# A change to a kernel

A Trainium2 kernel in Tile. Each change is traced through the code before it is run; then its result is given, and at the end why.

## The inputs

From the reference program:

~~~python
D_MODEL = 1024
BATCH = 1
SEQ = 512
DEPTH = 1
CTX_LEN = 256
GRID_W = 64
W_R = 1280
H_R = 5
BW = W_R // H_R
LRU_C = 8.0
CONV_R = 4
CONV_R_LEFT = 2
W_G = 1024
H_G = 8
GC = W_G // H_G
CHUNK = 128
D_FF = 2816
N_MOD = 6
EPS = 1e-6
OFF_RX = 0
OFF_RG = OFF_RX + W_R
OFF_U = OFF_RG + W_R
OFF_V = OFF_U + W_G
OFF_GR = OFF_V + W_G
OFF_GG = OFF_GR + D_MODEL
N_IN = OFF_GG + D_MODEL
kernel_name = "hybrid_rglru_gmlp_convffn_diffusion_block"
_first_inputs = setup_inputs
_narrow_inputs = setup_inputs
~~~

The reference program's inputs, by name, type and shape:

~~~text
x: float32 [1, 512, 1024]
c: float32 [1, 1024]
ctx: float32 [1, 256, 1024]
c_ctx: float32 [1024]
w_mod: float32 [1, 1024, 6144]
b_mod: float32 [1, 6144]
g_norm1: float32 [1, 1024]
w_in: float32 [1, 1024, 6656]
conv_w: float32 [1, 4, 1280]
conv_b: float32 [1, 1280]
lru_lam: float32 [1, 2, 1280]
lru_wa: float32 [1, 2, 5, 256, 256]
lru_ba: float32 [1, 2, 1280]
lru_wx: float32 [1, 2, 5, 256, 256]
lru_bx: float32 [1, 2, 1280]
g_v: float32 [1, 1024]
w_s: float32 [1, 8, 128, 128]
b_s: float32 [1, 128, 8]
w_pr: float32 [1, 1280, 1024]
w_pg: float32 [1, 1024, 1024]
w_out: float32 [1, 1024, 1024]
g_norm2: float32 [1, 1024]
w_up: float32 [1, 1024, 5632]
ffn_conv_w: float32 [1, 3, 3, 2816]
ffn_conv_b: float32 [1, 2816]
w_down: float32 [1, 2816, 1024]
g_final: float32 [1024]
~~~

## The kernel

This version passes the check below. Parts that the changes do not touch are left out, as marked.

~~~python
from contextlib import ExitStack
from itertools import count
import numpy as np
import concourse.bass as bass
import concourse.tile as tile
from concourse import mybir
from concourse.masks import make_identity
from concourse._compat import with_exitstack
F32 = mybir.dt.float32
F32R = mybir.dt.float32r
AF = mybir.ActivationFunctionType
ALU = mybir.AluOpType
PSUM = bass.MemoryType.PSUM
P = 128
D = 1024
T = 512
TC = 256
TT = T + TC
KD = D // P
W_R = 1280
NR = W_R // P
NH = 5
NG = 8
D_FF = 2816
NF = D_FF // P
GRID_W = 64
ROWS = T // GRID_W
EPS = 1e-6
BLK = 1024
NFIRST = 2
GR_AT = {4: (2, 3), 5: (4, 5, 6, 7)}
LEAD = 1
WARM = 24
CTX_AT = 3
STAGES = ((0, 12), (12, 22))
_cols = {}
_n = 0
for _name, _w in (
    ("bmod", 48), ("g1", 8), ("g2", 8), ("convw", 40), ("convb", 10),
    ("lam", 20), ("ba", 20), ("bx", 20), ("gv", 8), ("ffw", NF * 9), ("ffb", NF),
):
    _cols[_name] = _n
    _n += _w
NS = _n
class Weights:
    def __init__(self, tc, raw, hl, ahead):
        self.tc, nc = tc, tc.nc
        self.nc, self.raw, self.hl, self.ahead = nc, raw, hl, ahead
        self.boost = 0
        self.behind = self.last = None
        self.chain = None
        self.units = []
        self.blocks = []
        self.loaded = 0
        self.split = 0
        self.taken = 0
        self.tiles = {}
    def queued(self, dma):
        if self.chain is not None:
            if self.last is not None:
                self.chain(dma, self.last)
            self.last = dma
    def add(self, src, sizes, on_pool=False, extra=False):
        u = len(self.units)
        self.units.append((src, sum(sizes)))
        at = 0
        for n in sizes:
            self.blocks.append((u, at, n, on_pool, extra))
            at += n
    def load(self, u):
        while self.loaded <= u:
            src, n = self.units[self.loaded]
            t = self.raw.tile([P, 2 * BLK], F32, tag="raw", name=f"raw{self.loaded}")
            self.queued(self.nc.sync.dma_start(t[:, :n], src))
            self.tiles[self.loaded] = t
            self.loaded += 1
        return self.tiles[u]
    def prepare(self, upto):
        nc = self.nc
        while self.split <= min(upto, len(self.blocks) - 1):
            u, at, n, on_pool, extra = self.blocks[self.split]
            r = self.load(u)[:, at : at + n]
            hl = self.extra if extra else self.hl
            h = hl.tile([P, n], F32R, tag="wh", name=f"wh{self.split}")
            l = hl.tile([P, n], F32R, tag="wl", name=f"wl{self.split}")
            cast = nc.scalar.copy(h[:, :n], r)
            if self.behind is not None:
                self.behind(cast)
            eng = nc.gpsimd if on_pool else nc.vector
            eng.tensor_tensor(l[:, :n], r, h[:, :n].bitcast(F32), op=ALU.subtract)
            self.tiles["b", self.split] = (h, l)
            self.split += 1
    def take(self, ahead=None):
        i = self.taken
        self.taken += 1
        with self.tc.high_priority(offset=self.boost):
            self.prepare(i + (self.ahead if ahead is None else ahead))
        return self.tiles.pop(("b", i))
@with_exitstack
def hybrid_block(ctx: ExitStack, tc: tile.TileContext, a: dict, out: bass.AP):
    nc = tc.nc
    def pool(name, bufs=1, side="left"):
        return tc.tile_pool(name=name, bufs=bufs, side=side, reuse_waits="tile")
    def opened(name, bufs=1, side="left"):
        stack = ExitStack()
        return stack, stack.enter_context(pool(name, bufs, side))
# ... lines 107 to 109 left out
    ps = ctx.enter_context(tc.tile_pool(name="ps", bufs=6, space=PSUM))
    psx = ctx.enter_context(tc.tile_pool(name="psx", bufs=1, space=PSUM))
    auxs = count()
    def after(ins, other):
        tc.add_manual_dep(ins.ins, other.ins.name,
                          mybir.DependencyInfo(mybir.DependencyClass.NoSync, mybir.DependencyReason.DATA), reason="order")
        return ins
    def mm_tile(name):
        return ps.tile([P, T], F32, tag="mm", name=name)
    def aux_tile(name, slot=None):
        slot = next(auxs) % 2 if slot is None else slot
        return psx.tile([P, T], F32, tag=f"aux{slot}", name=name)
    def mm3(o, wh, wl, xh, xl, first, last):
        nc.tensor.matmul(o, wh, xh, start=first, stop=False)
        nc.tensor.matmul(o, wh, xl, start=False, stop=False)
        nc.tensor.matmul(o, wl, xh, start=False, stop=last)
    W = Weights(tc, wraw, whl, ahead=2)
    FW = (4 + NFIRST) * P
    for k in range(2):
        W.add(a["w_first"][0][:, k * FW : (k + 1) * FW], [FW], extra=True)
    for i in range(1, 4):
        W.add(a["w_first"][i], [FW] * 2, extra=True)
    def add_tiles(name, j, n=BLK, **kw):
        W.add(a[name][j], [n, n], **kw)
    for h in range(1, NH + 1):
# ... lines 135 to 143 left out
    for i in range(4):
        add_tiles("w_v", i)
    for i in range(5):
        add_tiles("w_pr", i)
    for jp in range(4):
        add_tiles("w_u", jp)
    for jp in range(4):
        add_tiles("w_gg", jp)
        add_tiles("w_pg", jp)
    for i in range(4):
        add_tiles("w_out", i)
    for i0, i1 in STAGES:
        for i in range(i0, i1):
            add_tiles("w_up", i, on_pool=i <= 1, extra=i == 0)
        for hf in range(2):
            for i in range(i0 // 2, i1 // 2):
                W.add(a["w_down"][hf, i], [BLK])
    sm = glob.tile([P, NS], F32, name="sm")
    def col(name, i, n=1):
        o = _cols[name] + i
        return sm[:, o : o + n]
    ident = glob.tile([P, P], F32, name="ident")
    make_identity(nc, ident)
    ones = glob.tile([P, P], F32, name="ones")
    nc.gpsimd.memset(ones, 1.0)
    cbx = glob.tile([P, D], F32, name="cbx")
    sc = glob.tile([P, KD], F32, name="sc")
    eps = glob.tile([P, 1], F32, name="eps")
    nc.gpsimd.memset(eps, EPS)
    inverse, roots = {}, {}
    def rstd_of(p, ss, tag, n=1, bias=None):
        r = p.tile([P, n], F32, tag=f"{tag}r", name=f"{tag}r", bufs=2)
        roots[tag] = nc.scalar.activation(r, ss, AF.Sqrt, scale=1.0 / D, bias=eps if bias is None else bias)
        inverse[tag] = nc.vector.reciprocal(r, r)
        return r
    def spread_rows(o, r, n):
        for t in range(n):
            mm = nc.tensor.matmul(o[:, t * P : (t + 1) * P], r[:, t : t + 1].to_broadcast([P, P]), ident,
                                  start=True, stop=True)
        return mm
    hxp, hx_pool = opened("hx")
    hxh = hx_pool.tile([P, KD, T], F32R, name="hxh")
    hxl = hx_pool.tile([P, KD, T], F32R, name="hxl")
    rxp, rx_pool = opened("rx", side="right")
    hch = rx_pool.tile([P, KD, TC], F32R, name="hch")
    hcl = rx_pool.tile([P, KD, TC], F32R, name="hcl")
    exp, W.extra = opened("whl1", bufs=KD, side="right")
    rx_ps, rg_ps = {}, {}
    with pool("pro", side="right") as pro:
        crow = pro.tile([2 * KD, P], F32, name="crow")
        W.chain = after
        W.queued(nc.sync.dma_start(crow, a["c_row"]))
        wms = {}
        def load_mod(k):
            wms[k] = pro.tile([P, 2, KD, P], F32, tag="wm", name=f"wm{k}", bufs=3)
            W.queued(nc.sync.dma_start(wms[k].rearrange("p s k c -> p (s k c)"), a["w_mod01"][k]))
        xin = pro.tile([P, KD, T], F32, name="xin")
        cin = pro.tile([P, KD, TC], F32, name="cin")
# ... lines 202 to 209 left out
        sig = pro.tile([2 * KD, P], F32, name="sig")
        nc.scalar.activation(sig, crow, AF.Sigmoid)
        rooted = nc.scalar.activation(pro.tile([2 * KD, 1], F32, name="root"), sig[:, 0:1], AF.Sqrt)
        nc.vector.tensor_tensor(sig, sig, crow, op=ALU.mult)
        c32 = pro.tile([P, KD, 32], F32, name="c32")
        nc.gpsimd.memset(c32, 0.0)
        warm = mm_tile("warm")
        ahead = None
        psc = mm_tile("psc")
        for n in range(WARM):
            if n == WARM // 4:
                ahead = after(nc.tensor.transpose(psc[:, : 2 * KD], sig, ident[: 2 * KD, : 2 * KD]), ahead)
            mm = nc.tensor.matmul(warm[:, :P], ident, ones, start=True, stop=True)
            ahead = after(mm, ahead) if ahead else mm
        nc.vector.tensor_copy(c32[:, :, 0:2], psc[:, : 2 * KD].rearrange("p (n k) -> p k n", n=2))
        copied = nc.vector.tensor_copy(sc, psc[:, :KD])
        sel = pro.tile([P, 2, 2], F32, name="sel")
        quarters = ident.rearrange("p (s h c) -> p s h c", s=2, h=2)
        nc.gpsimd.tensor_tensor(sel, quarters[:, :, 0, 0:2], quarters[:, :, 1, 0:2], op=ALU.add)
        bm1 = pro.tile([P, KD, 2], F32, name="bm1")
        mss = {}
        def mod_cols(k, behind):
            pm = aux_tile(f"pm{k}", 1)
            for kk in range(KD // 2):
                for s in range(2):
                    for h in range(2):
                        at = 64 * s + 32 * h
                        mm = nc.tensor.matmul(pm[at : at + 32, :P], c32[:, 4 * h + kk, :], wms[k][:, s, 4 * h + kk, :],
                                              start=kk == 0, stop=kk == KD // 2 - 1, tile_position=(0, at))
                        if kk == 0 and s == 0 and h == 0:
                            after(mm, behind)
            rows = pro.tile([P, P], F32, tag="mrow", name=f"mrow{k}", bufs=2)
            nc.scalar.copy(rows, pm[:, :P])
            nc.tensor.matmul(pm[:, P : P + 4], rows, sel.rearrange("p s n -> p (s n)"), start=True, stop=True)
            ms = mss[k] = pro.tile([P, 2, 2], F32, tag="ms", name=f"ms{k}", bufs=KD)
            nc.vector.tensor_tensor(ms, pm[:, P : P + 4].rearrange("p (s n) -> p n s", s=2),
                                    bm1[:, k].unsqueeze(1).to_broadcast([P, 2, 2]), op=ALU.add)
            nc.vector.tensor_scalar(ms[:, :, 1], ms[:, :, 1], col("g1", k), None, op0=ALU.mult)
        rb = pro.tile([P, TT], F32, name="rb")
        ones1 = ones[:, 0:1]
        def norm_sums(name, x, r0, n, gate=lambda ins, k: ins):
            sqs = pro.tile([P, r0], F32, name=f"sqs{name}")
            gate(nc.scalar.activation(sqs, x[:, 0, :], AF.Square), 0)
            for k in range(1, KD):
                q = pro.tile([P, T], F32, tag="sq", name=f"sq{name}{k}", bufs=3)[:, :r0]
                gate(nc.scalar.activation(q, x[:, k, :], AF.Square), k)
                add = nc.vector.tensor_tensor(sqs, sqs, q, op=ALU.add)
                if name == "x" and k == 1:
                    after(add, copied)
            pss = aux_tile(f"pss{name}", 0)
            for t in range(n):
                mm = nc.tensor.matmul(pss[:, t : t + 1], sqs[:, t * P : (t + 1) * P], ones1, start=True, stop=True)
            r = rstd_of(pro, pss[:, :n], f"n1{name}", n)
            prb = aux_tile(f"rb{name}", 0)[:, :r0]
            return prb, spread_rows(prb, r, n), mm
        prb, _, summed = norm_sums("x", xin, T, T // P, lambda ins, j: after(ins, rooted))
        hxs = [roots["n1x"]]
        W.behind = lambda cast: after(cast, hxs[-1])
        turned = inverse["n1x"]
        after(nc.vector.tensor_copy(bm1[:, :, 0], col("bmod", 0, KD)), turned)
        after(nc.vector.tensor_scalar(bm1[:, :, 1], col("bmod", KD, KD), 1.0, None, op0=ALU.add), turned)
        mod_cols(0, summed)
        gr_ps = {j: mm_tile(f"gr{j}") for j in range(NFIRST)}
        for j in range(2):
            rx_ps[j] = mm_tile(f"rx{j}")
            rg_ps[j] = mm_tile(f"rg{j}")
        starts = {}
        def products(k, wh, wl, outs):
            xs = ((hxh[:, k, :], hxl[:, k, :]), (hch[:, k, :], hcl[:, k, :]))
            for o, j, n in outs:
                c = slice(j * P, (j + 1) * P)
                for m, (w, x) in enumerate(((wh, xs[n][0]), (wh, xs[n][1]), (wl, xs[n][0]))):
                    first, last = k == 0 and m == 0, k == KD - 1 and m == 2
                    mm = nc.tensor.matmul(o, w[:, c], x, start=first and (n == 0 or j == 0), stop=last and (n == 0 or j == 1))
                    if (first or last) and n:
                        if j:
                            after(mm, shared)
                        shared = mm
                        if first and not j:
                            starts["c"] = mm
            return mm
        OUTS = [(rx_ps[j], j, 0) for j in range(2)] + [(rg_ps[j], 2 + j, 0) for j in range(2)]
        OUTS += [(gr_ps[j], 4 + j, 0) for j in range(NFIRST)]
        PARTS = ((xin, TC, TT, hxh, hxl), (cin, 0, TC, hch, hcl))
        def mod_h(k, n, spread=None):
            src, lo, hi, dh, dl = PARTS[n]
            x, sh = src[:, k, :], mss[k][:, n, 0:1]
            nc.vector.scalar_tensor_tensor(x, x, mss[k][:, n, 1:2], rb[:, lo:hi] if spread is None else spread,
                                           op0=ALU.mult, op1=ALU.mult)
            act = nc.scalar.activation(dh[:, k, :], x, AF.Identity, bias=sh)
            if n == 0:
                hxs.append(act)
            nc.vector.scalar_tensor_tensor(dl[:, k, :], x, sh, dh[:, k, :].bitcast(F32), op0=ALU.add, op1=ALU.subtract)
# ... lines 303 to 305 left out
        blks, ready = [], 0
        for k in range(KD):
# ... lines 308 to 317 left out
            if k == 0:
                W.queued(nc.sync.dma_start(cin.rearrange("p k t -> p (k t)"), a["ctx"]))
            mm = products(k, *blks[k], OUTS[:1])
            if k + 1 < KD:
                mod_cols(k + 1, mm)
                mod_h(k + 1, 0)
            last = products(k, *blks[k], OUTS[1:])
            if k == CTX_AT + 1:
                cprb, _, _ = norm_sums("c", cin, TC, TC // P, lambda ins, j: after(ins, hxs[CTX_AT + 1 + j // 4]))
                normed = nc.scalar.copy(rb[:, :TC], cprb)
            if k > CTX_AT + 1:
                for _ in range(3):
                    if ready < KD:
                        mod_h(ready, 1)
                        ready += 1
        rxc = aux_tile("rxc", 0)
        COUTS = [(rxc[:, j * TC : (j + 1) * TC], j, 1) for j in range(2)]
        for k in range(KD):
            products(k, *blks[k], COUTS)
        after(starts["c"], last)
        for j in range(2):
            rx_ps[j] = (rx_ps[j], COUTS[j][0])
        W.prepare(KD + 1)
        W.chain = W.behind = None
    exp.close()
    W.boost = 1000
    amp, am_pool = opened("am")
    am = am_pool.tile([P, KD, T], F32, name="am")
    for j, pg in gr_ps.items():
        gated = nc.scalar.activation(am[:, j, :], pg, AF.Sigmoid)
    with pool("cb") as cp:
        cs = cp.tile([P, D], F32, name="cs")
# ... lines 350 to 352 left out
    yr = yr_pool.tile([P, NR, T], F32, name="yr")
    def gemm(o, blk, xh, xl, nk=KD):
        wh, wl = blk
        for k in range(nk):
            c = slice(k * P, (k + 1) * P)
            mm3(o, wh[:, c], wl[:, c], xh[:, k, :], xl[:, k, :], k == 0, k == nk - 1)
    lam = col("lam", 0, 20)
    nsp8 = glob.tile([P, 20], F32, name="nsp8")
    sp4 = glob.tile([P, 20], F32, name="sp4")
    with pool("lamp") as lp:
        z = lp.tile([P, 20], F32, name="z")
        s = lp.tile([P, 20], F32, name="s")
        s2 = lp.tile([P, 20], F32, name="s2")
        q = lp.tile([P, 20], F32, name="q")
        after(nc.vector.scalar_tensor_tensor(z, lam, -1.0, lam, op0=ALU.mult, op1=ALU.max), inverse["n1c"])
        after(nc.scalar.activation(z, z, AF.Exp, scale=-1.0), gated)
# ... lines 369 to 380 left out
    lru = rxp.enter_context(pool("lru", side="right"))
    PADW = 2 + TC + 2 + T + 1
    CW = PADW - 3
    XO = TC + 2
    pads = []
    for i in range(2):
        t = lru.tile([P, PADW], F32, name=f"pad{i}")
# ... lines 388 to 392 left out
    def rx_head(h):
        if h > 0:
            for jj in range(2):
                j = 2 * h + jj
                blk = W.take()
                rx_ps[j] = (mm_tile(f"rx{j}"), mm_tile(f"rxc{j}")[:, :TC])
                gemm(rx_ps[j][0], blk, hxh, hxl)
                gemm(rx_ps[j][1], blk, hch, hcl)
        xr[h] = lru.tile([P, 2, TT], F32, tag="xr", name=f"xr{h}", bufs=2)
        xrh[h] = lru.tile([P, 2, TT], F32R, tag="xrh", name=f"xrh{h}")
        xrl[h] = lru.tile([P, 2, TT], F32R, tag="xrl", name=f"xrl{h}")
        for jj in range(2):
            j = 2 * h + jj
            px, pc = rx_ps.pop(j)
            pad = pads[jj]
            nc.scalar.copy(pad[:, 2 : 2 + TC], pc)
            nc.scalar.copy(pad[:, 4 + TC : 4 + TC + T], px)
            acc = lru.tile([P, CW], F32, tag="cacc", name=f"cacc{j}", bufs=1)
            nc.vector.tensor_scalar(acc, pad[:, 0:CW], col("convw", 4 * j), col("convb", j),
                                    op0=ALU.mult, op1=ALU.add)
            for k in (1, 2):
                nc.vector.scalar_tensor_tensor(acc, pad[:, k : k + CW], col("convw", 4 * j + k), acc,
                                               op0=ALU.mult, op1=ALU.add)
            for lo, n, at in ((0, TC, 0), (XO, T, TC)):
                nc.vector.scalar_tensor_tensor(xr[h][:, jj, at : at + n], pad[:, lo + 3 : lo + 3 + n],
                                               col("convw", 4 * j + 3), acc[:, lo : lo + n],
                                               op0=ALU.mult, op1=ALU.add)
            nc.scalar.copy(xrh[h][:, jj, :], xr[h][:, jj, :])
            nc.vector.tensor_tensor(xrl[h][:, jj, :], xr[h][:, jj, :], xrh[h][:, jj, :].bitcast(F32),
                                    op=ALU.subtract)
    def rg_head(h):
        for jj in range(2):
            j = 2 * h + jj
            if h > 0:
                rg_ps[j] = mm_tile(f"rg{j}")
                gemm(rg_ps[j], W.take(), hxh, hxl)
            rgs[j] = lru.tile([P, T], F32, tag="rg", name=f"rgs{j}", bufs=3)
            nc.scalar.activation(rgs[j], rg_ps.pop(j), AF.Gelu_apprx_tanh)
    def gates_head(h):
        r, i, av = {}, {}, {}
        for d in range(2):
            wh, wl = W.take()
            for jj in range(2):
# ... lines 436 to 438 left out
                r[u] = lru.tile([P, TT], F32, tag="r", name=f"r{h}{u}", bufs=4)
                i[u] = lru.tile([P, TT], F32, tag="i", name=f"i{h}{u}", bufs=4)
# ... lines 441 to 451 left out
        for u in range(4):
            ci = 10 * (u // 2) + 2 * h + u % 2
            av[u] = lru.tile([P, TT], F32, tag="a", name=f"a{h}{u}", bufs=4)
# ... lines 455 to 475 left out
    def merge_gate(j):
        pg = mm_tile(f"gr{j}")
        gemm(pg, W.take(), hxh, hxl)
        nc.scalar.activation(am[:, j, :], pg, AF.Sigmoid)
# ... lines 480 to 489 left out
    rxp.close()
    late = ctx.enter_context(pool("late", side="right"))
    m5 = late.tile([P, D], F32, name="m5")
    nc.gpsimd.dma_start(m5, a["rows"][0])
    mcol = late.tile([P, 3, KD], F32, name="mcol")
    vp, v_pool = opened("v", side="right")
    vg = v_pool.tile([P, 4, D], F32, name="vg")
    yhp, yh_pool = opened("yrhl", side="right")
    yrh = yh_pool.tile([P, NR, T], F32R, name="yrh")
    yrl = yh_pool.tile([P, NR, T], F32R, name="yrl")
    for hf in range(2):
        pv = [mm_tile(f"v{hf}{t}") for t in range(4)]
        for kb in range(4):
            wh, wl = W.take()
            for t in range(4):
                for q in range(2):
# ... lines 506 to 510 left out
    for j in range(0, NR, 2):
        nc.scalar.copy(yrh[:, j : j + 2, :], yr[:, j : j + 2, :])
        nc.vector.tensor_tensor(yrl[:, j : j + 2, :], yr[:, j : j + 2, :], yrh[:, j : j + 2, :].bitcast(F32),
                                op=ALU.subtract)
    yrp.close()
    mop, mo_pool = opened("mod")
    for t in range(4):
        junk = mo_pool.tile([P, D], F32, tag="junk", name=f"vj{t}")
        ss = mo_pool.tile([P, 1], F32, tag="vss", name=f"vss{t}", bufs=2)
        nc.scalar.activation(junk, vg[:, t, :], AF.Square, accum_out=ss)
        r = rstd_of(mo_pool, ss, "nv")
        nc.vector.tensor_scalar(vg[:, t, :], vg[:, t, :], r, None, op0=ALU.mult)
    macc = []
    def mod_step(n, k, p):
        wm = p.tile([P, D], F32, tag="wmod", name=f"wmod{n}{k}", bufs=2)
        nc.gpsimd.dma_start(wm, a["w_mod25"][n - 2, k])
        if n < 5:
            m = mcol[:, n - 2, k : k + 1]
            nc.vector.scalar_tensor_tensor(wm, wm, 1.0, cbx, op0=ALU.mult, op1=ALU.mult, accum_out=m)
            if k == KD - 1:
                m = mcol[:, n - 2, :]
                nc.vector.tensor_tensor(m, m, col("bmod", 8 * n, KD), op=ALU.add)
                if n == 4:
                    nc.vector.scalar_tensor_tensor(m, m, 1.0, col("g2", 0, KD), op0=ALU.add, op1=ALU.mult)
        elif k == 0:
            macc.append(late.tile([P, D], F32, name="macc"))
            nc.vector.tensor_scalar(macc[0], wm, sc[:, k : k + 1], None, op0=ALU.mult)
        else:
            nc.vector.scalar_tensor_tensor(macc[0], wm, sc[:, k : k + 1], macc[0], op0=ALU.mult, op1=ALU.add)
    def mod_rows5():
        for hf in range(2):
            c = slice(hf * T, (hf + 1) * T)
            pb = aux_tile(f"mb{hf}")
            nc.tensor.matmul(pb, ones, macc[0][:, c], start=True, stop=True)
            nc.vector.tensor_tensor(m5[:, c], m5[:, c], pb, op=ALU.add)
# ... lines 546 to 560 left out
    mgh = mg_pool.tile([P, KD, T], F32R, name="mgh")
    mgl = mg_pool.tile([P, KD, T], F32R, name="mgl")
    ygp, yg_pool = opened("yg", side="right")
    ygh = yg_pool.tile([P, KD, T], F32R, name="ygh")
    ygl = yg_pool.tile([P, KD, T], F32R, name="ygl")
    with pool("sp") as sp:
        wst = sp.tile([P, NG, P], F32, name="wst")
        nc.gpsimd.dma_start(wst, a["w_st"])
        bsb = sp.tile([P, NG, P], F32, name="bsb")
        nc.gpsimd.dma_start(bsb, a["b_sb"])
        for j in range(NG):
            pu = mm_tile(f"u{j}")
            gemm(pu, W.take(), hxh, hxl)
            ug = sp.tile([P, T], F32, tag="ug", name=f"ug{j}", bufs=2)
            nc.scalar.activation(ug, pu, AF.Gelu_apprx_tanh)
            pz = mm_tile(f"s{j}")
            for n in range(4):
                nc.tensor.matmul(pz[:, n * P : (n + 1) * P], vg[:, n, j * P : (j + 1) * P], wst[:, j, :],
                                 start=True, stop=True)
            s = sp.tile([P, 4, P], F32, tag="s", name=f"s{j}s", bufs=2)
            for n in range(4):
                nc.vector.scalar_tensor_tensor(s[:, n, :], pz[:, n * P : (n + 1) * P], col("gv", j), bsb[:, j, :],
                                               op0=ALU.mult, op1=ALU.add)
            nc.vector.tensor_tensor(ug, ug, s.rearrange("p n c -> p (n c)"), op=ALU.mult)
            nc.scalar.copy(ygh[:, j, :], ug)
            nc.vector.tensor_tensor(ygl[:, j, :], ug, ygh[:, j, :].bitcast(F32), op=ALU.subtract)
            mod_step(4, j, sp)
    with pool("gg") as gg:
        for jp in range(4):
            gr = {}
            for jj in range(2):
                j = 2 * jp + jj
                pg = mm_tile(f"gg{j}")
                gemm(pg, W.take(), hxh, hxl)
                gr[jj] = gg.tile([P, T], F32, tag="gate", name=f"gg{j}s", bufs=4)
                nc.scalar.activation(gr[jj], pg, AF.Sigmoid)
            for jj in range(2):
                j = 2 * jp + jj
                pp = mm_tile(f"pg{j}")
                gemm(pp, W.take(), ygh, ygl)
                nc.vector.tensor_tensor(gr[jj], pp, gr[jj], op=ALU.mult)
                nc.vector.tensor_tensor(gr[jj], gr[jj], am[:, j, :], op=ALU.add)
                nc.scalar.copy(mgh[:, j, :], gr[jj])
                nc.vector.tensor_tensor(mgl[:, j, :], gr[jj], mgh[:, j, :].bitcast(F32), op=ALU.subtract)
                mod_step(5, j, gg)
    ygp.close()
    amp.close()
    hxp.close()
    x1p = ctx.enter_context(pool("x1"))
    x1c = x1p.tile([P, KD, T], F32, name="x1c")
    for i in range(4):
        nc.gpsimd.dma_start(x1c[:, 2 * i : 2 * i + 2, :].rearrange("p k t -> p (k t)"), a["xc"][i])
    x1 = x1p.tile([P, 4, D], F32, name="x1")
    gfb = x1p.tile([P, D], F32, name="gfb")
    nc.gpsimd.dma_start(gfb, a["rows"][1])
    h2_pool = ctx.enter_context(pool("h2"))
    h2h = h2_pool.tile([P, KD, T], F32R, name="h2h")
    h2l = h2_pool.tile([P, KD, T], F32R, name="h2l")
    def gemm_part(o, blk, xh, xl, lo, hi, ks):
        wh, wl = blk
        for k in ks:
            c = slice(k * P, (k + 1) * P)
            mm3(o[:, lo:hi], wh[:, c], wl[:, c], xh[:, k, lo:hi], xl[:, k, lo:hi], k == 0, k == KD - 1)
    HALVES = ((0, T // 2), (T // 2, T))
    pu, blk = {}, {}
    exp, W.extra = opened("whl2", bufs=2, side="right")
    with pool("norm") as norm:
        nc.scalar.activation(norm.tile([P, 1], F32, name="warm"), ones[:, 0:1], AF.Sqrt)
        sqs = norm.tile([P, T], F32, name="sqs")
        def out_post(j, po, lo, hi):
            x = x1c[:, j, lo:hi]
            nc.vector.scalar_tensor_tensor(x, po[:, lo:hi], mcol[:, 0, j : j + 1], x, op0=ALU.mult, op1=ALU.add)
            if j == 0:
                nc.scalar.activation(sqs[:, lo:hi], x, AF.Square)
                return
            sq = norm.tile([P, T], F32, tag="sq", name=f"osq{j}{lo}", bufs=2)
            nc.scalar.activation(sq[:, lo:hi], x, AF.Square)
            nc.vector.tensor_tensor(sqs[:, lo:hi], sqs[:, lo:hi], sq[:, lo:hi], op=ALU.add)
        def norm2(lo, hi):
            n = (hi - lo) // P
            pss = aux_tile(f"qss{lo}")
            for t in range(n):
                nc.tensor.matmul(pss[:, t : t + 1], sqs[:, lo + t * P : lo + (t + 1) * P], ones[:, 0:1],
                                 start=True, stop=True)
            r = rstd_of(norm, pss[:, :n], "n2", n)
            prb = aux_tile(f"qrb{lo}")[:, : hi - lo]
            spread_rows(prb, r, n)
            rb = norm.tile([P, hi - lo], F32, tag="rb", name=f"rb2{lo}", bufs=2)
            nc.scalar.copy(rb, prb)
            for k in range(KD):
                h = norm.tile([P, hi - lo], F32, tag="h", name=f"h2{lo}{k}", bufs=4)
                sh = mcol[:, 1, k : k + 1]
                nc.vector.scalar_tensor_tensor(h, x1c[:, k, lo:hi], mcol[:, 2, k : k + 1], rb,
                                               op0=ALU.mult, op1=ALU.mult)
                nc.scalar.activation(h2h[:, k, lo:hi], h, AF.Identity, bias=sh)
                nc.vector.scalar_tensor_tensor(h2l[:, k, lo:hi], h, sh, h2h[:, k, lo:hi].bitcast(F32),
                                               op0=ALU.add, op1=ALU.subtract)
        SPLIT = 5
        for j in range(SPLIT):
            po = mm_tile(f"o{j}")
            gemm(po, W.take(), mgh, mgl)
            out_post(j, po, 0, T)
            if j == 1:
                mod_rows5()
        pos, blks = {}, {}
        for j in range(SPLIT, KD):
            pos[j] = mm_tile(f"o{j}")
            blks[j] = W.take()
        FIRST = ((0, 0), (0, 1), (1, 0), (1, 1))
        def out_half(lo, hi):
            for j in range(SPLIT, KD):
                gemm_part(pos[j], blks[j], mgh, mgl, lo, hi, range(KD))
                out_post(j, pos[j], lo, hi)
        def up_half(lo, hi, ks):
            for k in ks:
                for u in FIRST:
                    gemm_part(pu[u], blk[u], h2h, h2l, lo, hi, [k])
        out_half(*HALVES[0])
        norm2(*HALVES[0])
        out_half(*HALVES[1])
        for u in FIRST:
            pu[u] = mm_tile(f"up{u[0]}{u[1]}")
        for n, u in enumerate(FIRST):
            blk[u] = W.take(ahead=3 - n)
        up_half(*HALVES[0], range(KD // 2))
        norm2(*HALVES[1])
        up_half(*HALVES[0], range(KD // 2, KD))
        up_half(*HALVES[1], range(KD))
    exp.close()
    mgp.close()
    vp.close()
    def residual(t, hf, po, p, tag, lo=0, hi=T):
        c = slice(hf * T + lo, hf * T + hi)
        tmp = p.tile([P, T], F32, tag="res", name=f"res{tag}{t}{hf}{lo}", bufs=2)[:, lo:hi]
        nc.vector.tensor_tensor(tmp, po[:, : hi - lo], m5[:, c], op=ALU.mult)
        nc.vector.tensor_tensor(x1[:, t, c], x1[:, t, c], tmp, op=ALU.add)
    left = {}
    def sum_sq(t, c0, c1):
        junk = fw.tile([P, T], F32, tag="junk", name=f"fj{t}{c0}", bufs=2)
        ss = fw.tile([P, 1], F32, tag="ss", name=f"fss{t}{c0}", bufs=12)
        nc.scalar.activation(junk[:, : c1 - c0], x1[:, t, c0:c1], AF.Square, accum_out=ss)
        return ss
    def final_left(t):
        left[t] = sum_sq(t, 0, T)
        nc.vector.tensor_scalar(left[t], left[t], 1.0 / D, EPS, op0=ALU.mult, op1=ALU.add)
        nc.gpsimd.tensor_tensor(x1c[:, t, :], x1[:, t, :T], gfb[:, :T], op=ALU.mult)
    def final_right(t, cuts):
        sums = [sum_sq(t, T + lo, T + hi) for lo, hi in cuts]
        for x in sums[:-1]:
            nc.vector.scalar_tensor_tensor(left[t], x, 1.0 / D, left[t], op0=ALU.mult, op1=ALU.add)
        r = rstd_of(fw, sums[-1], "n3", bias=left[t])
        rows = out[t * P : (t + 1) * P]
        a0, a1 = x1c[:, t, :], x1[:, t, T:]
        nc.scalar.activation(a0, a0, AF.Copy, scale=r)
        nc.sync.dma_start(rows[:, :T], a0)
        nc.vector.scalar_tensor_tensor(a1, a1, r, gfb[:, T:], op0=ALU.mult, op1=ALU.mult)
        nc.sync.dma_start(rows[:, T:], a1)
    def token_major(t):
        for hf in range(2):
            tp = aux_tile(f"tq{t}{hf}")
            for q in range(4):
                nc.tensor.transpose(tp[:, q * P : (q + 1) * P], x1c[:, 4 * hf + q, t * P : (t + 1) * P], ident)
            nc.scalar.copy(x1[:, t, hf * T : (hf + 1) * T], tp)
    fp, f_pool = opened("f", side="right")
    fw = ctx.enter_context(pool("ffn"))
    fs = {}
    def up_post(i, pg, pv):
        g3 = pg.rearrange("p (r c) -> p r c", c=GRID_W)
        acc = fw.tile([P, ROWS, GRID_W], F32, tag="acc", name=f"acc{i}", bufs=2)
        nc.scalar.activation(acc, g3, AF.Identity, scale=col("ffw", 9 * i + 4), bias=col("ffb", i))
        for q in (0, 1, 2, 3, 5, 6, 7, 8):
            dy, dx = q // 3 - 1, q % 3 - 1
            r0, r1 = max(0, -dy), ROWS - max(0, dy)
            c0, c1 = max(0, -dx), GRID_W - max(0, dx)
            o = acc[:, r0:r1, c0:c1]
            nc.vector.scalar_tensor_tensor(o, g3[:, r0 + dy : r1 + dy, c0 + dx : c1 + dx], col("ffw", 9 * i + q), o,
                                           op0=ALU.mult, op1=ALU.add)
        accf = acc.rearrange("p r c -> p (r c)")
        nc.scalar.activation(accf, accf, AF.Gelu_apprx_tanh)
        f = fw.tile([P, T], F32, tag="f", name=f"f{i}", bufs=2)
        nc.vector.tensor_tensor(f, accf, pv, op=ALU.mult)
        fh = f_pool.tile([P, T], F32R, tag="fh", name=f"fh{i}", bufs=14)
        fl = f_pool.tile([P, T], F32R, tag="fl", name=f"fl{i}", bufs=14)
        nc.scalar.copy(fh, f)
        nc.vector.tensor_tensor(fl, f, fh.bitcast(F32), op=ALU.subtract)
        fs[i] = (fh, fl)
    def down_mm(o, t, blk, k0, nk, first, last, lo=0, hi=T):
        wh, wl = blk
        for q in range(nk):
            fh, fl = fs[k0 + q]
            xs, ws = slice(t * P, (t + 1) * P), slice(q * T + lo, q * T + hi)
            mm3(o[:, : hi - lo], fh[:, xs], fl[:, xs], wh[:, ws], wl[:, ws], first and q == 0, last and q == nk - 1)
# ... lines 753 to 788 left out
_SHAPES_OUT = (1, T, D)
# ... lines 790 to 805 left out
    wm = np.asarray(v["w_mod"][0])
# ... lines 807 to 809 left out
    def stat(w, nk):
        w = np.asarray(w)
        return w.reshape(nk, P, -1, P).transpose(2, 1, 0, 3)
    def pairs(w, nk=KD):
        s = stat(w, nk)
        return f(s.reshape(s.shape[0] // 2, 2, P, nk * P).transpose(0, 2, 1, 3).reshape(-1, P, 2 * nk * P))
    def mov(w):
        w = np.asarray(w).reshape(-1, 4, P, 2, T)
        return f(w.transpose(3, 0, 2, 1, 4).reshape(-1, P, 4 * T))
    wi = np.asarray(v["w_in"][0])
    orx, org, ou, ov, ogr, ogg = 0, W_R, 2 * W_R, 2 * W_R + D, 2 * W_R + 2 * D, 2 * W_R + 3 * D
    first = np.concatenate([wi[:, orx : orx + 256], wi[:, org : org + 256], wi[:, ogr : ogr + NFIRST * P]], axis=1)
# ... lines 822 to 829 left out
    lru = np.stack([np.asarray(v["lru_wa"][0]), np.asarray(v["lru_wx"][0])])
# ... lines 831 to 842 left out
def kernel(**inputs):
# ... lines 844 to 847 left out
    for name, arr in _layout(inputs).items():
        arrays[f"in_{name}"] = arr
        aps[name] = nc.dram_tensor(f"in_{name}", arr.shape, F32, kind="ExternalInput").ap()
    out = nc.dram_tensor("out_0", (T, D), F32, kind="ExternalOutput").ap()
# ... lines 852 to 856 left out
~~~

## The check

Each version is built for the chip and then run in the instruction-level simulator with its race detector on. The run must end, and the outputs must be finite and agree with the reference within bounds. A version can fail by a data race, a semaphore race, a deadlock, NaN or inf, wrong values, a read of memory that it has not written, or a refusal by the build. The simulator fills memory that was never written with NaN and refuses most reads of bytes that still belong to an earlier tile. Tile gives a tile its slot at its first write; tiles of one tag take their slots in the order in which the code first writes them, while other ready work may be reordered; a deadlock over slots is found when the kernel is built. The race detector takes semaphore waits and drains, with what follows from them, as order. Queue order serves between TensorE's matmuls and transposes, except in the row-tile case below; on another engine it does not order a compute instruction's write after an earlier compute instruction's read, whatever the distance. It also counts as data races, when nothing orders them, two engines on one PSUM bank and 32-partition quadrant, reads included; two matmuls from different row tiles of one tiling mode into one bank and quadrant; and two Pool instructions in which different Q7 cores both read or both write the same 16 partitions, the cores being counted from each operand's start partition. A wait on an engine's compute instruction covers its earlier compute instructions. Most reads of SBUF or PSUM bytes last written under another tensor's name are refused, padding included.

## Change 1, to the kernel above

~~~diff
--- before.py
+++ after.py
@@ -30,7 +30,7 @@
 NFIRST = 2
 GR_AT = {4: (2, 3), 5: (4, 5, 6, 7)}
 LEAD = 1
-WARM = 24
+WARM = 15
 CTX_AT = 3
 STAGES = ((0, 12), (12, 22))
 _cols = {}
@@ -81,8 +81,9 @@
             u, at, n, on_pool, extra = self.blocks[self.split]
             r = self.load(u)[:, at : at + n]
             hl = self.extra if extra else self.hl
-            h = hl.tile([P, n], F32R, tag="wh", name=f"wh{self.split}")
-            l = hl.tile([P, n], F32R, tag="wl", name=f"wl{self.split}")
+            w = n if extra else BLK
+            h = hl.tile([P, w], F32R, tag="wh", name=f"wh{self.split}")
+            l = hl.tile([P, w], F32R, tag="wl", name=f"wl{self.split}")
             cast = nc.scalar.copy(h[:, :n], r)
             if self.behind is not None:
                 self.behind(cast)
@@ -154,7 +155,7 @@
         add_tiles("w_out", i)
     for i0, i1 in STAGES:
         for i in range(i0, i1):
-            add_tiles("w_up", i, on_pool=i <= 1, extra=i == 0)
+            add_tiles("w_up", i, extra=i <= 1)
         for hf in range(2):
             for i in range(i0 // 2, i1 // 2):
                 W.add(a["w_down"][hf, i], [BLK])
@@ -214,61 +215,97 @@
         c32 = pro.tile([P, KD, 32], F32, name="c32")
         nc.gpsimd.memset(c32, 0.0)
         warm = mm_tile("warm")
-        ahead = None
+        line = []
+        def in_line(mm):
+            if line:
+                after(mm, line[-1])
+            line.append(mm)
+            return mm
+        def idle(n):
+            for _ in range(n):
+                in_line(nc.tensor.matmul(warm[:, :P], ident, ones, start=True, stop=True))
         psc = mm_tile("psc")
-        for n in range(WARM):
-            if n == WARM // 4:
-                ahead = after(nc.tensor.transpose(psc[:, : 2 * KD], sig, ident[: 2 * KD, : 2 * KD]), ahead)
-            mm = nc.tensor.matmul(warm[:, :P], ident, ones, start=True, stop=True)
-            ahead = after(mm, ahead) if ahead else mm
+        idle(WARM // 3)
+        in_line(nc.tensor.transpose(psc[:, : 2 * KD], sig, ident[: 2 * KD, : 2 * KD]))
+        idle(WARM - WARM // 3)
         nc.vector.tensor_copy(c32[:, :, 0:2], psc[:, : 2 * KD].rearrange("p (n k) -> p k n", n=2))
         copied = nc.vector.tensor_copy(sc, psc[:, :KD])
         sel = pro.tile([P, 2, 2], F32, name="sel")
         quarters = ident.rearrange("p (s h c) -> p s h c", s=2, h=2)
         nc.gpsimd.tensor_tensor(sel, quarters[:, :, 0, 0:2], quarters[:, :, 1, 0:2], op=ALU.add)
-        bm1 = pro.tile([P, KD, 2], F32, name="bm1")
+        bm1 = pro.tile([P, KD], F32, name="bm1")
         mss = {}
-        def mod_cols(k, behind):
+        def mod_strips(k, order):
             pm = aux_tile(f"pm{k}", 1)
             for kk in range(KD // 2):
                 for s in range(2):
                     for h in range(2):
                         at = 64 * s + 32 * h
-                        mm = nc.tensor.matmul(pm[at : at + 32, :P], c32[:, 4 * h + kk, :], wms[k][:, s, 4 * h + kk, :],
-                                              start=kk == 0, stop=kk == KD // 2 - 1, tile_position=(0, at))
-                        if kk == 0 and s == 0 and h == 0:
-                            after(mm, behind)
+                        order(nc.tensor.matmul(pm[at : at + 32, :P], c32[:, 4 * h + kk, :], wms[k][:, s, 4 * h + kk, :],
+                                               start=kk == 0, stop=kk == KD // 2 - 1, tile_position=(0, at)))
             rows = pro.tile([P, P], F32, tag="mrow", name=f"mrow{k}", bufs=2)
-            nc.scalar.copy(rows, pm[:, :P])
-            nc.tensor.matmul(pm[:, P : P + 4], rows, sel.rearrange("p s n -> p (s n)"), start=True, stop=True)
+            return pm, rows, nc.scalar.copy(rows, pm[:, :P])
+        def mod_turn(k, pm, rows):
+            mm = nc.tensor.matmul(pm[:, P : P + 4], rows, sel.rearrange("p s n -> p (s n)"), start=True, stop=True)
             ms = mss[k] = pro.tile([P, 2, 2], F32, tag="ms", name=f"ms{k}", bufs=KD)
-            nc.vector.tensor_tensor(ms, pm[:, P : P + 4].rearrange("p (s n) -> p n s", s=2),
-                                    bm1[:, k].unsqueeze(1).to_broadcast([P, 2, 2]), op=ALU.add)
-            nc.vector.tensor_scalar(ms[:, :, 1], ms[:, :, 1], col("g1", k), None, op0=ALU.mult)
+            nc.vector.tensor_scalar(ms[:, :, 1], pm[:, P + 2 : P + 4], bm1[:, k : k + 1], col("g1", k),
+                                    op0=ALU.add, op1=ALU.mult)
+            nc.vector.tensor_scalar(ms[:, :, 0], pm[:, P : P + 2], col("bmod", k), None, op0=ALU.add)
+            return mm
+        def mod_cols(k, behind):
+            first = []
+            def order(mm):
+                if not first:
+                    after(mm, behind)
+                first.append(mm)
+            mod_turn(k, *mod_strips(k, order)[:2])
         rb = pro.tile([P, TT], F32, name="rb")
         ones1 = ones[:, 0:1]
-        def norm_sums(name, x, r0, n, gate=lambda ins, k: ins):
-            sqs = pro.tile([P, r0], F32, name=f"sqs{name}")
-            gate(nc.scalar.activation(sqs, x[:, 0, :], AF.Square), 0)
+        def norm_sums(name, x, r0, n):
+            sqs = pro.tile([P, T], F32, tag="sqs", name=f"sqs{name}")[:, :r0]
+            gate = lambda k: hxs[CTX_AT + 1 + k // 4]
+            after(nc.scalar.activation(sqs, x[:, 0, :], AF.Square), gate(0))
             for k in range(1, KD):
-                q = pro.tile([P, T], F32, tag="sq", name=f"sq{name}{k}", bufs=3)[:, :r0]
-                gate(nc.scalar.activation(q, x[:, k, :], AF.Square), k)
-                add = nc.vector.tensor_tensor(sqs, sqs, q, op=ALU.add)
-                if name == "x" and k == 1:
-                    after(add, copied)
+                q = pro.tile([P, T], F32, tag="sq", name=f"sq{name}{k}", bufs=4)[:, :r0]
+                after(nc.scalar.activation(q, x[:, k, :], AF.Square), gate(k))
+                nc.vector.tensor_tensor(sqs, sqs, q, op=ALU.add)
             pss = aux_tile(f"pss{name}", 0)
             for t in range(n):
-                mm = nc.tensor.matmul(pss[:, t : t + 1], sqs[:, t * P : (t + 1) * P], ones1, start=True, stop=True)
+                nc.tensor.matmul(pss[:, t : t + 1], sqs[:, t * P : (t + 1) * P], ones1, start=True, stop=True)
             r = rstd_of(pro, pss[:, :n], f"n1{name}", n)
             prb = aux_tile(f"rb{name}", 0)[:, :r0]
-            return prb, spread_rows(prb, r, n), mm
-        prb, _, summed = norm_sums("x", xin, T, T // P, lambda ins, j: after(ins, rooted))
-        hxs = [roots["n1x"]]
+            spread_rows(prb, r, n)
+            return prb
+        sqs = {0: pro.tile([P, T], F32, tag="sqs", name="sqx0")}
+        for k in range(1, KD):
+            sqs[k] = pro.tile([P, T], F32, tag="sq", name=f"sqx{k}", bufs=4)
+        for k in range(KD - 1):
+            after(nc.scalar.activation(sqs[k], xin[:, k, :], AF.Square), rooted)
+        for k in range(1, 4):
+            add = nc.vector.tensor_tensor(sqs[0], sqs[0], sqs[k], op=ALU.add)
+            if k == 1:
+                after(add, copied)
+        add = after(nc.vector.tensor_tensor(sqs[7], xin[:, 7, :], xin[:, 7, :], op=ALU.mult), add)
+        nc.vector.tensor_tensor(sqs[6], sqs[6], sqs[7], op=ALU.add)
+        pss = aux_tile("pssx", 0)
+        for k in (0, 4, 5, 6):
+            for t in range(4):
+                in_line(nc.tensor.matmul(pss[:, t : t + 1], sqs[k][:, t * P : (t + 1) * P], ones1,
+                                         start=k == 0 and t == 0, stop=k == 6 and t == 3))
+            if k != 6:
+                idle(1)
+        r = rstd_of(pro, pss[:, :4], "n1x", 4)
+        pm, rows, turn = mod_strips(0, in_line)
+        prb = aux_tile("rbx", 0)
+        for t in range(4):
+            in_line(nc.tensor.matmul(prb[:, t * P : (t + 1) * P], r[:, t : t + 1].to_broadcast([P, P]), ident,
+                                     start=True, stop=True))
+            if t == 1:
+                in_line(mod_turn(0, pm, rows))
+        idle(6)
+        hxs = [turn]
         W.behind = lambda cast: after(cast, hxs[-1])
-        turned = inverse["n1x"]
-        after(nc.vector.tensor_copy(bm1[:, :, 0], col("bmod", 0, KD)), turned)
-        after(nc.vector.tensor_scalar(bm1[:, :, 1], col("bmod", KD, KD), 1.0, None, op0=ALU.add), turned)
-        mod_cols(0, summed)
+        after(nc.vector.tensor_scalar(bm1, col("bmod", KD, KD), 1.0, None, op0=ALU.add), add)
         gr_ps = {j: mm_tile(f"gr{j}") for j in range(NFIRST)}
         for j in range(2):
             rx_ps[j] = mm_tile(f"rx{j}")
@@ -281,6 +318,8 @@
                 for m, (w, x) in enumerate(((wh, xs[n][0]), (wh, xs[n][1]), (wl, xs[n][0]))):
                     first, last = k == 0 and m == 0, k == KD - 1 and m == 2
                     mm = nc.tensor.matmul(o, w[:, c], x, start=first and (n == 0 or j == 0), stop=last and (n == 0 or j == 1))
+                    if first and not n:
+                        after(mm, line[-1])
                     if (first or last) and n:
                         if j:
                             after(mm, shared)
@@ -323,7 +362,7 @@
                 mod_h(k + 1, 0)
             last = products(k, *blks[k], OUTS[1:])
             if k == CTX_AT + 1:
-                cprb, _, _ = norm_sums("c", cin, TC, TC // P, lambda ins, j: after(ins, hxs[CTX_AT + 1 + j // 4]))
+                cprb = norm_sums("c", cin, TC, TC // P)
                 normed = nc.scalar.copy(rb[:, :TC], cprb)
             if k > CTX_AT + 1:
                 for _ in range(3):
@@ -407,7 +446,7 @@
             pad = pads[jj]
             nc.scalar.copy(pad[:, 2 : 2 + TC], pc)
             nc.scalar.copy(pad[:, 4 + TC : 4 + TC + T], px)
-            acc = lru.tile([P, CW], F32, tag="cacc", name=f"cacc{j}", bufs=1)
+            acc = lru.tile([P, 896], F32, tag="cacc", name=f"cacc{j}", bufs=1)[:, :CW]
             nc.vector.tensor_scalar(acc, pad[:, 0:CW], col("convw", 4 * j), col("convb", j),
                                     op0=ALU.mult, op1=ALU.add)
             for k in (1, 2):
@@ -491,7 +530,7 @@
     late = ctx.enter_context(pool("late", side="right"))
     m5 = late.tile([P, D], F32, name="m5")
     nc.gpsimd.dma_start(m5, a["rows"][0])
-    mcol = late.tile([P, 3, KD], F32, name="mcol")
+    mcol = late.tile([P, P // KD, KD], F32, name="mcol")
     vp, v_pool = opened("v", side="right")
     vg = v_pool.tile([P, 4, D], F32, name="vg")
     yhp, yh_pool = opened("yrhl", side="right")
@@ -521,8 +560,8 @@
         r = rstd_of(mo_pool, ss, "nv")
         nc.vector.tensor_scalar(vg[:, t, :], vg[:, t, :], r, None, op0=ALU.mult)
     macc = []
-    def mod_step(n, k, p):
-        wm = p.tile([P, D], F32, tag="wmod", name=f"wmod{n}{k}", bufs=2)
+    def mod_step(n, k, p, bufs=2):
+        wm = p.tile([P, D], F32, tag="wmod", name=f"wmod{n}{k}", bufs=bufs)
         nc.gpsimd.dma_start(wm, a["w_mod25"][n - 2, k])
         if n < 5:
             m = mcol[:, n - 2, k : k + 1]
@@ -578,13 +617,11 @@
                 nc.tensor.matmul(pz[:, n * P : (n + 1) * P], vg[:, n, j * P : (j + 1) * P], wst[:, j, :],
                                  start=True, stop=True)
             s = sp.tile([P, 4, P], F32, tag="s", name=f"s{j}s", bufs=2)
-            for n in range(4):
-                nc.vector.scalar_tensor_tensor(s[:, n, :], pz[:, n * P : (n + 1) * P], col("gv", j), bsb[:, j, :],
-                                               op0=ALU.mult, op1=ALU.add)
+            nc.vector.scalar_tensor_tensor(s, pz.rearrange("p (n c) -> p n c", n=4), col("gv", j),
+                                           bsb[:, j].unsqueeze(1).to_broadcast([P, 4, P]), op0=ALU.mult, op1=ALU.add)
             nc.vector.tensor_tensor(ug, ug, s.rearrange("p n c -> p (n c)"), op=ALU.mult)
             nc.scalar.copy(ygh[:, j, :], ug)
             nc.vector.tensor_tensor(ygl[:, j, :], ug, ygh[:, j, :].bitcast(F32), op=ALU.subtract)
-            mod_step(4, j, sp)
     with pool("gg") as gg:
         for jp in range(4):
             gr = {}
@@ -602,7 +639,8 @@
                 nc.vector.tensor_tensor(gr[jj], gr[jj], am[:, j, :], op=ALU.add)
                 nc.scalar.copy(mgh[:, j, :], gr[jj])
                 nc.vector.tensor_tensor(mgl[:, j, :], gr[jj], mgh[:, j, :].bitcast(F32), op=ALU.subtract)
-                mod_step(5, j, gg)
+                mod_step(4, j, gg, 3)
+                mod_step(5, j, gg, 3)
     ygp.close()
     amp.close()
     hxp.close()
@@ -610,7 +648,6 @@
     x1c = x1p.tile([P, KD, T], F32, name="x1c")
     for i in range(4):
         nc.gpsimd.dma_start(x1c[:, 2 * i : 2 * i + 2, :].rearrange("p k t -> p (k t)"), a["xc"][i])
-    x1 = x1p.tile([P, 4, D], F32, name="x1")
     gfb = x1p.tile([P, D], F32, name="gfb")
     nc.gpsimd.dma_start(gfb, a["rows"][1])
     h2_pool = ctx.enter_context(pool("h2"))
@@ -623,7 +660,7 @@
             mm3(o[:, lo:hi], wh[:, c], wl[:, c], xh[:, k, lo:hi], xl[:, k, lo:hi], k == 0, k == KD - 1)
     HALVES = ((0, T // 2), (T // 2, T))
     pu, blk = {}, {}
-    exp, W.extra = opened("whl2", bufs=2, side="right")
+    exp, W.extra = opened("whl2", bufs=4, side="right")
     with pool("norm") as norm:
         nc.scalar.activation(norm.tile([P, 1], F32, name="warm"), ones[:, 0:1], AF.Sqrt)
         sqs = norm.tile([P, T], F32, name="sqs")
@@ -636,7 +673,7 @@
             sq = norm.tile([P, T], F32, tag="sq", name=f"osq{j}{lo}", bufs=2)
             nc.scalar.activation(sq[:, lo:hi], x, AF.Square)
             nc.vector.tensor_tensor(sqs[:, lo:hi], sqs[:, lo:hi], sq[:, lo:hi], op=ALU.add)
-        def norm2(lo, hi):
+        def sums2(lo, hi):
             n = (hi - lo) // P
             pss = aux_tile(f"qss{lo}")
             for t in range(n):
@@ -647,12 +684,16 @@
             spread_rows(prb, r, n)
             rb = norm.tile([P, hi - lo], F32, tag="rb", name=f"rb2{lo}", bufs=2)
             nc.scalar.copy(rb, prb)
+            return rb
+        def norm2(rb, lo, hi):
             for k in range(KD):
                 h = norm.tile([P, hi - lo], F32, tag="h", name=f"h2{lo}{k}", bufs=4)
                 sh = mcol[:, 1, k : k + 1]
                 nc.vector.scalar_tensor_tensor(h, x1c[:, k, lo:hi], mcol[:, 2, k : k + 1], rb,
                                                op0=ALU.mult, op1=ALU.mult)
-                nc.scalar.activation(h2h[:, k, lo:hi], h, AF.Identity, bias=sh)
+                turned = nc.scalar.activation(h2h[:, k, lo:hi], h, AF.Identity, bias=sh)
+                if lo and k == KD // 2:
+                    W.behind = lambda cast: after(cast, turned)
                 nc.vector.scalar_tensor_tensor(h2l[:, k, lo:hi], h, sh, h2h[:, k, lo:hi].bitcast(F32),
                                                op0=ALU.add, op1=ALU.subtract)
         SPLIT = 5
@@ -665,7 +706,7 @@
         pos, blks = {}, {}
         for j in range(SPLIT, KD):
             pos[j] = mm_tile(f"o{j}")
-            blks[j] = W.take()
+            blks[j] = W.take(ahead=2 + j - SPLIT)
         FIRST = ((0, 0), (0, 1), (1, 0), (1, 1))
         def out_half(lo, hi):
             for j in range(SPLIT, KD):
@@ -676,15 +717,17 @@
                 for u in FIRST:
                     gemm_part(pu[u], blk[u], h2h, h2l, lo, hi, [k])
         out_half(*HALVES[0])
-        norm2(*HALVES[0])
+        rb = sums2(*HALVES[0])
         out_half(*HALVES[1])
+        norm2(rb, *HALVES[0])
         for u in FIRST:
             pu[u] = mm_tile(f"up{u[0]}{u[1]}")
         for n, u in enumerate(FIRST):
             blk[u] = W.take(ahead=3 - n)
-        up_half(*HALVES[0], range(KD // 2))
-        norm2(*HALVES[1])
-        up_half(*HALVES[0], range(KD // 2, KD))
+        up_half(*HALVES[0], range(3))
+        rb = sums2(*HALVES[1])
+        up_half(*HALVES[0], range(3, KD))
+        norm2(rb, *HALVES[1])
         up_half(*HALVES[1], range(KD))
     exp.close()
     mgp.close()
@@ -723,6 +766,7 @@
             nc.scalar.copy(x1[:, t, hf * T : (hf + 1) * T], tp)
     fp, f_pool = opened("f", side="right")
     fw = ctx.enter_context(pool("ffn"))
+    x1 = fw.tile([P, 4, D], F32, name="x1")
     fs = {}
     def up_post(i, pg, pv):
         g3 = pg.rearrange("p (r c) -> p r c", c=GRID_W)
~~~

### Trace

1. Hunks in order.
- `WARM` goes 24 → 15.
- `prepare` allocates `wh`/`wl` `BLK` wide unless `extra`.
- `w_up` blocks lose `on_pool`, and `extra` covers i 0 and 1.
- Prologue: warm-up matmuls chained through `line`; `bm1` becomes [P, KD]; `mod_cols` is split into `mod_strips` and `mod_turn`; `norm_sums` serves only the context; the x norm is written inline; the `bm1` write changes form and place.
- `products` gains an `after` on `line[-1]`; the `norm_sums("c", ...)` call changes.
- `cacc` becomes 896 wide, sliced to `CW`; `mcol` becomes [P, 16, 8].
- `mod_step` takes `bufs`; step 4 moves from `sp` to `gg` with 3 slots.
- The four operations into `s` become one.
- `x1` moves from `x1p` to `fw`; `whl2` goes from 2 to 4 slots.
- `norm2` is split into `sums2` and `norm2`, with `W.behind` set inside; the `ahead` values and the `up_half` order change.

2. `WARM`: 15 // 3 = 5 idle matmuls, then the transpose into `psc`, then 10 more. All go through `in_line`, so each hangs on the one before. `line` is empty only for the first. `warm` and `psc` are separate "mm" tiles, and `warm` is only overwritten. No cycle forms, since every edge points backwards.

3. `w = n if extra else BLK`: could a block be wider than 1024? The visible non-extra blocks use `BLK` or the default `n=BLK`. Lines 135 to 143 are left out and are not guessed at. Readers use slices of what `h[:, :n]` and `l[:, :n]` wrote. The slot already has the tag's largest size.

4. Inline x norm. `sqs[0]` is tag "sqs"; `sqs[1..7]` are tag "sq" with 4 slots. First writes in code order are Square for k = 0..6, then the VectorE multiply into `sqs[7]`. `sqs[5]` needs the slot of `sqs[1]`, which is released by the add for k = 1. `sqs[6]` needs that of `sqs[2]`, and `sqs[7]` that of `sqs[3]`, both released by the adds for k = 2 and 3. Of the Squares, those adds need only 0..3; the add for k = 1 is also placed behind `copied`, which needs no Square. `sqs[4]` takes the fourth slot. The multiply for `sqs[7]` is placed after the last `add`, which is k = 3. No slot cycle exists.
The sum is complete: `sqs[0]` holds 0+1+2+3, `sqs[6]` holds 6+7, and 4 and 5 stand alone. The matmul loop runs over (0, 4, 5, 6).

5. Flags on `pss`: `start=k == 0 and t == 0` is true once. That matmul clears the bank's bits in all four quadrants. Columns 1..3 at k = 0 find their bits clear and overwrite, and later k values add. The Trainium skill states that one `first_mm` followed by groups in disjoint columns works this way. The order is fixed by `in_line`. The idle matmuls between them write `warm`, another bank. This one holds.

6. `mod_strips(0, in_line)` writes `pm` in aux slot 1 through four column tiles at partitions 0, 32, 64 and 96, each with its own quadrant and its own start at kk = 0. It returns the ScalarE copy as `turn`. The copy writes `rows`, and `mod_turn` then runs a matmul of `rows` by `sel` into columns 128..131 of `pm`. That has start=True, which clears bits but not data. `sel` was written by Pool beforehand.

7. `mod_turn(0, pm, rows)` is called in the row-spreading loop:
`if t == 1: in_line(mod_turn(0, pm, rows))`.
Its first VectorE instruction is
`nc.vector.tensor_scalar(ms[:, :, 1], pm[:, P + 2 : P + 4], bm1[:, k : k + 1], col("g1", k), ...)`.
The question is who wrote `bm1[:, 0:1]` before this. `bm1` is created by `bm1 = pro.tile([P, KD], F32, name="bm1")` after the omitted lines 202 to 209, so none of those can write it. Between its creation and the loop the printed lines are complete: `mss`, the function definitions, `rb`, `ones1`, the squares, `pss`, `r`, the strips and `prb`. None writes `bm1`.

8. The only write is
`after(nc.vector.tensor_scalar(bm1, col("bmod", KD, KD), 1.0, None, op0=ALU.add), add)`.
It stands after the loop, after `idle(6)`, after `hxs = [turn]` and after the `W.behind` assignment. Before the change, the `bm1` writes stood ahead of `mod_cols(0, summed)`; now the k = 0 reader precedes them. Could the `after(..., add)` edge pull the write ahead? It only places the write behind the last sum add. Dependencies are taken from the order of accesses in the code, so the pair becomes a write after a read: the write waits for the reader. The reader never waits for the write on any schedule. For k = 1..7, `mod_cols(k + 1, mm)` comes later and reads written columns. Only the first trip is wrong, and it is wrong every time.

9. What that read meets: `bm1` has no first write when it is read, so it has no slot by then and no bytes under its name. In the simulator such bytes are NaN, or are refused as another tile's. Taken further, `mss[0][:, n, 1:2]` would carry NaN into `mod_h` for k = 0 and into every product. The illegal read comes earlier.

10. Operands of the split form: `sel` columns are ordered (s, n), so P..P+1 is shift and P+2..P+3 is scale. The op computes (pm + (1+b)) * g1, which matches the old arithmetic. Two pointer scalars, both fp32, and one PSUM tensor input are legal on VectorE.

11. `products`: `if first and not n: after(mm, line[-1])` points back at the last idle matmul. `line` is not extended later. `norm_sums("c")` reads `hxs[4]` and `hxs[5]`. At k = 5, `mod_h(k + 1, 0)` has made `hxs` at least 7 long (lines 308 to 317 are left out), so the indices exist.

12. `s`: `pz` viewed as [P, 4, 128] and `bsb[:, j].unsqueeze(1).to_broadcast([P, 4, P])` give the four old operations at once, with one PSUM input. `mcol` slices still index 0..2. The `gg` pool becomes 4 × 2 KiB + 3 × 4 KiB = 20 KiB, below the old `sp` of 24 KiB. `mod_step(4, ...)` still ends before `mcol[:, 2]` is read in `norm2`.

13. Extra blocks: `w_out` gives 8 blocks. Takes 5, 6 and 7 with ahead 2, 3 and 4 reach blocks 7, 9 and 11, and blocks 8..11 are the four extras in four slots. `FIRST` never reaches block 12. `whl2` grows by 16 KiB and `x1` frees 16 KiB there. `x1` is first used by functions called after its new creation. `W.behind` binds late to the k = 7 activation, which lies behind all later casts and depends on none of them. The PSUM order of `pos` before `pu` is unchanged.

14. Weighing: the later hunks show nothing. The certain fault is the k = 0 read of `bm1` ahead of its only write, in the prologue. The forecast is a failure by a read of memory never written. It might instead be reported as NaN, or by the build because the tile has no slot yet, but the cause is the read.

Verdict before the run: it reads memory that it has not written, or goes out of bounds (chance of passing: 3 in 100).

### Result

The version read memory that it had not written, or went out of bounds.

~~~text
RuntimeError: Attempt to read data for sbuf tensor bm1_146 (id: 28) accessed memory that's uninitialized
~~~

## Trying a fix

Steps 7 to 9 found this fault. The message's `bm1_146` is the [P, KD] tile `bm1`, read at k = 0 through `mod_turn(0, pm, rows)`; 146 and id 28 are only labels. The tile's single write must precede that call in the code.

~~~diff
--- before.py
+++ after.py
@@ -296,4 +296,5 @@
                 idle(1)
         r = rstd_of(pro, pss[:, :4], "n1x", 4)
+        after(nc.vector.tensor_scalar(bm1, col("bmod", KD, KD), 1.0, None, op0=ALU.add), add)
         pm, rows, turn = mod_strips(0, in_line)
         prb = aux_tile("rbx", 0)
@@ -306,5 +307,4 @@
         hxs = [turn]
         W.behind = lambda cast: after(cast, hxs[-1])
-        after(nc.vector.tensor_scalar(bm1, col("bmod", KD, KD), 1.0, None, op0=ALU.add), add)
         gr_ps = {j: mm_tile(f"gr{j}") for j in range(NFIRST)}
         for j in range(2):
~~~

With the write of `bm1` ahead of `mod_strips` and `mod_turn`, the k = 0 read becomes a read after a write, and Tile orders it. The edge to `add` still points backwards, so no cycle appears, and no tile or slot is added. The old version reached a read in the simulator, so the build had passed. The remaining risk is a later race or wrong value that the early stop hid; the printed code shows none. Chance of passing: 86 in 100.

The patched version passed the check.

The run confirms that the early write of `bm1` closes the read and that the check finds nothing else in the patched version, which was not run on a chip. The patch cures the fault: the k = 0 reader now depends on the value that it uses. The VectorE operation only moves ahead of the strips, still behind `add`. The later hunks passed together, so none is proven alone.

## Why change 1 failed

Tile takes dependencies from accesses in code order. A write that stands after a reader becomes a write after a read and waits for that reader, and a scheduling edge such as `after(..., add)` cannot reverse the pair. The message and the code order decide the case. Before the change, both parts of `bm1` were written ahead of `mod_cols(0, summed)`.

A chip would be harmed too (not run). SBUF would hand over whatever it held, and that would enter the scales of block 0, for x and for the context, and the products built on them.

The trace in hindsight. Steps 7 and 8 decided it: the k = 0 reader and the single later write.

Step 8 is wrong in one detail: it says that the edge places the write behind the last sum add. At that line `add` is the multiply into `sqs[7]`, and the last sum, into `sqs[6]`, stands after that multiply with no edge to the write.

Step 11 is false in "At k = 5". `norm_sums("c", ...)` is called at `k == CTX_AT + 1`, which is k = 4. By then the printed calls of `mod_h` cover k = 1..5, so with `turn` they give `hxs` at least 6 entries, where k = 5 would give 7, and the indices 4 and 5 exist. Step 13 also has one relation reversed: the k = 7 activation lies ahead of the later casts, and `after(cast, turned)` places them behind it. None of these slips touches the verdict.

Lines 135 to 143 and 308 to 317 were marked unseen. Step 9 expected no bytes under the name of `bm1`, and NaN or a refusal as another tile's bytes; the message names the tensor `bm1_146` and refuses the read as uninitialized. The patched version's pass agrees with step 14, which found nothing in the later hunks.

To carry over. When a change moves a read of a tile or its write, check that the bytes read are still written before that read in code order, with a helper's accesses counted where the helper is called. A scheduling edge on a later write does not bring it ahead of the read.
